# A change to a kernel

A Trainium2 kernel in Tile. Each change is traced through the code before it is run; then its result is given, and at the end why.

## The inputs

From the reference program:

~~~python
D_MODEL = 1024
BATCH = 1
SEQ = 512
DEPTH = 2
GRID_W = 64
CTX_LEN = 256
N_MIXERS = 2
N_SSD_LAYERS = (DEPTH + N_MIXERS - 1) // N_MIXERS
N_GM_LAYERS = DEPTH // N_MIXERS
N_MOD = 9
MACARON_W = 0.5
EPS = 1e-6
FFN_DIM = 2816
SSD_INNER = 2 * D_MODEL
SSD_HEAD_DIM = 64
SSD_HEADS = SSD_INNER // SSD_HEAD_DIM
SSD_GROUPS = 8
SSD_HPG = SSD_HEADS // SSD_GROUPS
SSD_STATE = 128
SSD_CONV = 5
SSD_CHUNK = 128
SSD_CONV_DIM = SSD_INNER + 2 * SSD_GROUPS * SSD_STATE
SSD_PROJ = SSD_INNER + SSD_CONV_DIM + 2 * SSD_HEADS
GM_CHUNK = 128
GM_INNER = 2 * D_MODEL
GM_GROUPS = 8
GM_GROUP_DIM = GM_INNER // GM_GROUPS
kernel_name = 'hybrid_ssd_gmlp_macaron_dit_block'
_first_inputs = setup_inputs
_narrow_inputs = setup_inputs
~~~

The reference program's inputs, by name, type and shape:

~~~text
x: float32 [1, 512, 1024]
c: float32 [1, 1024]
ctx: float32 [1, 256, 1024]
c_ctx: float32 [1024]
ada_w: float32 [2, 1024, 9216]
ada_b: float32 [2, 9216]
norm_g: float32 [2, 6, 1024]
ffn_w_in: float32 [2, 2, 1024, 5632]
ffn_w_out: float32 [2, 2, 2816, 1024]
ssd_w_in: float32 [1, 1024, 6208]
ssd_conv_w: float32 [1, 5, 4096]
ssd_conv_b: float32 [1, 4096]
ssd_dt_bias: float32 [1, 2, 32]
ssd_A_log: float32 [1, 2, 32]
ssd_D: float32 [1, 32]
ssd_norm_g: float32 [1, 2048]
ssd_w_out: float32 [1, 2048, 1024]
gm_w_in: float32 [1, 1024, 4096]
gm_v_g: float32 [1, 2048]
gm_v_b: float32 [1, 2048]
gm_w_s: float32 [1, 8, 128, 128]
gm_b_s: float32 [1, 8, 128]
gm_w_out: float32 [1, 2048, 1024]
~~~

## The kernel

This version passes the check below.

~~~python
import math
from contextlib import ExitStack, contextmanager
from itertools import chain, cycle, repeat
import concourse.bass as bass
import concourse.tile as tile
from concourse import mybir
F32 = mybir.dt.float32
F32R = mybir.dt.float32r
AF = mybir.ActivationFunctionType
ALU = mybir.AluOpType
PSUM = bass.MemoryType.PSUM
DRAM = bass.MemoryType.DRAM
D = 1024
SEQ = 512
CTX = 256
KC = 8
NT = 4
NTC = 2
FF = 2816
NFP = FF // 128
EPS = 1e-6
NG = 8
def f32(ap):
    return ap.bitcast(F32)
def build(tc, I, out, upto=99):
    nc = tc.nc
    es = ExitStack()
    V, S, G, T, Q = nc.vector, nc.scalar, nc.gpsimd, nc.tensor, nc.sync
    def pool(name, bufs=1, space=None, stack=None, side="left"):
        kw = {"side": side} if space is None else {"space": space}
        if space is not DRAM:
            kw["reuse_waits"] = "tile"
        return (stack or es).enter_context(tc.tile_pool(name=name, bufs=bufs, **kw))
    const = pool("const")
    up = pool("up")
    rawp = pool("rawp")
    wp = pool("wp")
    smp = pool("smp")
    psp = pool("psp", 8, PSUM)
    drp = pool("drp", 1, DRAM)
    cnt = [0]
    def nm(s):
        cnt[0] += 1
        return f"{s}_{cnt[0]}"
    def ps_tile(tag="ps", bufs=4):
        return psp.tile([128, 512], F32, tag=tag, name=nm("ps"), bufs=bufs)
    chp = pool("chp")
    def ja(shape=(128, 1024)):
        return chp.tile(list(shape), F32, tag="ja", name=nm("ja"), bufs=3)
    def ub(shape=(128, 1024)):
        return chp.tile(list(shape), F32, tag="ub", name=nm("ub"), bufs=2)
    def sm(n=1):
        return smp.tile([128, n], F32, tag=f"sm{n}", name=nm("sm"), bufs=12)
    NW = 8
    ring = [None]
    def extra_w(p, n, first=()):
        ring[0] = chain(first, cycle([(wp, "w", NW)] * NW + [(p, "w2", n)] * n))
    def w_tile(shape=(128, 1024)):
        p, tag, n = next(ring[0])
        return p.tile(list(shape), F32R, tag=tag, name=nm("w"), bufs=n)
    raws = [None]
    def extra_raw(p, n):
        raws[0] = cycle([(rawp, "raw", 3)] * 3 + [(p, "raw2", n)] * n)
    extra_raw(None, 0)
    def raw_tile(shape=(128, 1024)):
        p, tag, n = next(raws[0])
        return p.tile(list(shape), F32, tag=tag, name=nm("raw"), bufs=n)
    def split(src, h, l, eng=None):
        S.copy(out=h, in_=src)
        (eng or V).tensor_tensor(out=l, in0=src, in1=f32(h), op=ALU.subtract)
    def load_w(dram, shape=(128, 1024), eng=None):
        r = raw_tile(shape)
        Q.dma_start(out=r, in_=dram)
        h, l = w_tile(shape), w_tile(shape)
        split(r, h, l, eng)
        return h, l
    def mm(o, a, b, start, stop):
        T.matmul(o, a, b, start=start, stop=stop)
    sc = const.tile([128, D], F32, name="sc")
    Q.dma_start(out=sc, in_=I["c"].to_broadcast([128, D]))
    S.activation(sc, sc, AF.Silu)
    ident = const.tile([128, 128], F32, name="ident")
    S.dma_start(out=ident, in_=I["consts"][:, :128])
    cols = const.tile([128, 240], F32, name="cols")
    S.dma_start(out=cols, in_=I["cols"])
    ada_b = cols[:, 0:144].rearrange("p (l f) -> p l f", l=2)
    norm_g = cols[:, 144:240].rearrange("p (l s k) -> p l s k", l=2, s=6)
    neghalf = const.tile([128, 2], F32, name="neghalf")
    V.memset(neghalf[:, 0:1], -0.5)
    V.memset(neghalf[:, 1:2], EPS * D)
    nhalf, epsd = neghalf[:, 0:1], neghalf[:, 1:2]
    def load_x(src, stack):
        xp = pool(nm("xp"), stack=stack, side="right")
        ts = [xp.tile([128, D], F32, tag=f"x{t}", name=nm("x")) for t in range(NT)]
        for t in range(NT):
            Q.dma_start(out=ts[t], in_=src[t])
        return ts
    mods = const.tile([128, 2, 72], F32, name="mods")
    modc = const.tile([128, 40], F32, name="modc")
    pre = const.tile([128, 2, 3, 2, 8], F32, name="pre")
    prec = const.tile([128, 2, 2, 8], F32, name="prec")
    gates = const.tile([128, 8], F32, name="gates")
    gcol = const.tile([128, 8], F32, name="gcol")
    uh = up.tile([128, KC, SEQ], F32R, name="uh")
    ul = up.tile([128, KC, SEQ], F32R, name="ul")
    scc_box = [None]
    def ada_tile(l, f):
        r = raw_tile()
        Q.dma_start(out=r, in_=I["ada"][l, f])
        scc = scc_box[0]
        if l == 0 and f < 40 and scc is not None:
            j = ja()
            V.tensor_tensor_reduce(out=j, in0=r, in1=scc, op0=ALU.mult, op1=ALU.add, scale=1.0,
                                   scalar=0.0, accum_out=modc[:, f:f + 1])
        V.tensor_tensor_reduce(out=r, in0=r, in1=sc, op0=ALU.mult, op1=ALU.add, scale=1.0,
                               scalar=0.0, accum_out=mods[:, l, f:f + 1])
        if f % 8 == 7:
            m = f // 8
            fin_mod(l, m, mods[:, l], pre[:, l, m // 3])
            if l == 0 and f < 40 and scc is not None:
                fin_mod(l, m, modc, prec[:, m // 3])
    def fin_mod(l, m, md, dst):
        a = md[:, m * 8:m * 8 + 8]
        s = m // 3
        b = ada_b[:, l, m * 8:m * 8 + 8]
        if m % 3 == 0:
            V.tensor_tensor(out=dst[:, 1, :], in0=a, in1=b, op=ALU.add)
        elif m % 3 == 1:
            V.scalar_tensor_tensor(out=a, in0=a, scalar=1.0, in1=b, op0=ALU.add, op1=ALU.add)
            V.tensor_tensor(out=dst[:, 0, :], in0=a, in1=norm_g[:, l, 2 * s, :], op=ALU.mult)
        else:
            V.tensor_tensor(out=a, in0=a, in1=b, op=ALU.add)
    bgq = [(0, f) for f in range(16, 72)] + [(1, f) for f in range(72)]
    bgpos = [0]
    def bg(n):
        for _ in range(n):
            if bgpos[0] < len(bgq):
                ada_tile(*bgq[bgpos[0]])
                bgpos[0] += 1
    def bg_until(l, m):
        while bgpos[0] + 16 < l * 72 + m * 8 + 8:
            bg(1)
    def gg_row(l, s, md, weight):
        m = 3 * s + 2
        gsb = smp.tile([128, 8], F32, tag="gsb", name=nm("gsb"), bufs=2)
        V.scalar_tensor_tensor(out=gsb, in0=md[:, m * 8:m * 8 + 8], scalar=weight * 32.0,
                               in1=norm_g[:, l, 2 * s + 1, :], op0=ALU.mult, op1=ALU.mult)
        pt = ps_tile()
        T.transpose(out=pt[:8, :128], in_=gsb, identity=ident)
        g8 = smp.tile([8, 128], F32, tag="g8", name=nm("g8"), bufs=2)
        V.tensor_copy(g8, pt[:8, :128])
        d = drp.tile([1, D], F32, name=nm("ggd"))
        Q.dma_start(out=d.rearrange("o (a b) -> (o a) b", a=8), in_=g8)
        row = chp.tile([128, D], F32, tag="row", name=nm("row"), bufs=1)
        Q.dma_start(out=row, in_=d.to_broadcast([128, D]))
        return row
    def post_norm(ps2, x, row, y_extra=None):
        junk = ja()
        ss = sm(2)
        for h in range(2):
            S.activation(junk[:, h * 512:(h + 1) * 512], ps2[h], AF.Square, accum_out=ss[:, h:h + 1])
        v = sm(2)
        G.tensor_tensor(out=v[:, 0:1], in0=ss[:, 0:1], in1=epsd, op=ALU.add)
        G.tensor_tensor(out=v[:, 1:2], in0=v[:, 0:1], in1=ss[:, 1:2], op=ALU.add)
        r = sm()
        G.tensor_tensor(out=r, in0=v[:, 1:2], in1=nhalf, op=ALU.pow)
        for h in range(2):
            hs = slice(h * 512, (h + 1) * 512)
            V.scalar_tensor_tensor(out=junk[:, hs], in0=ps2[h], scalar=r, in1=row[:, hs],
                                   op0=ALU.mult, op1=ALU.mult)
        V.tensor_tensor(out=x, in0=x, in1=junk, op=ALU.add)
        return junk
    def pre_norm(x, ab, dh, dl, t, xr=None):
        xr = ja() if xr is None else xr
        ss, v, r = sm(), sm(), sm()
        S.activation(xr, x, AF.Square, accum_out=ss)
        G.tensor_tensor(out=v, in0=ss, in1=epsd, op=ALU.add)
        G.tensor_tensor(out=r, in0=v, in1=nhalf, op=ALU.pow)
        V.tensor_scalar(xr, x, r, 32.0, op0=ALU.mult, op1=ALU.mult)
        return lambda: to_features(xr, ab, dh, dl, t)
    def to_features(xr, ab, dh, dl, t):
        u = ub((128, KC, 128))
        for q in range(2):
            pt = ps_tile("pb" if q else "ps")
            for k in range(4):
                kk = q * 4 + k
                T.transpose(out=pt[:, k * 128:(k + 1) * 128], in_=xr[:, kk * 128:(kk + 1) * 128], identity=ident)
            for k in range(4):
                kk = q * 4 + k
                pk = pt[:, k * 128:(k + 1) * 128]
                if k % 2:
                    V.tensor_scalar(u[:, kk, :], pk, ab[:, 0, kk:kk + 1], ab[:, 1, kk:kk + 1],
                                    op0=ALU.mult, op1=ALU.add)
                else:
                    S.activation(u[:, kk, :], pk, AF.Identity, scale=ab[:, 0, kk:kk + 1], bias=ab[:, 1, kk:kk + 1])
        ts = slice(t * 128, (t + 1) * 128)
        a = S.copy(out=dh[:, :, ts], in_=u)
        b = V.tensor_tensor(out=dl[:, :, ts], in0=u, in1=f32(dh[:, :, ts]), op=ALU.subtract)
        lasts[:] = [a.ins, b.ins]
    lasts = []
    @contextmanager
    def behind(on):
        with ExitStack() as st:
            for i in lasts if on else ():
                st.enter_context(tc.issue_after(i))
            yield
    def fm_mm(ps, w, uhh, ull, lo, hi):
        wh, wl = w
        wh3, wl3 = (z.rearrange("p (k m) -> p k m", k=KC) for z in (wh, wl))
        for k in range(KC):
            mm(ps, wh3[:, k], uhh[:, k, lo:hi], k == 0, False)
            mm(ps, wh3[:, k], ull[:, k, lo:hi], False, False)
            mm(ps, wl3[:, k], uhh[:, k, lo:hi], False, k == KC - 1)
    posts = []
    def out_gen(src, nch, wdram, toks, post, tail=4, bgn=0, spilled=False, banks=None, inter=None, now=99, slots=None):
        nt = len(toks)
        ps = [[ps_tile(banks or ("pb" if h else "ps")) for h in range(2)] for _ in toks]
        t0, ntok = toks[0] * 128, nt * 128
        def prep_h(cp):
            hh, hl = w_tile((128, 2, ntok)), w_tile((128, 2, ntok))
            if spilled and cp not in spilled:
                hs = raw_tile((128, 2, ntok))
                Q.dma_start(out=hs, in_=src[cp][:, :, t0:t0 + ntok])
            else:
                hs = src[cp][:, :, t0:t0 + ntok]
            split(hs, hh, hl)
            return hh, hl
        def mms(c, w, hx, t):
            (wh, wl), (hh, hl) = w, hx
            i = c % 2
            ts = slice(t * 128, (t + 1) * 128)
            first, last = c == 0, c == nch - 1
            for h in range(2):
                hs = slice(h * 512, (h + 1) * 512)
                mm(ps[t][h], hh[:, i, ts], wh[:, hs], first, False)
                mm(ps[t][h], hh[:, i, ts], wl[:, hs], False, False)
                mm(ps[t][h], hl[:, i, ts], wh[:, hs], False, last)
        held, pend = [], []
        for cp in range(nch // 2):
            if slots and 2 * cp == nch - tail:
                ring[0] = chain(slots, ring[0])
            hx = prep_h(cp)
            for i in range(2):
                c = 2 * cp + i
                w = load_w(wdram[c])
                if c >= nch - tail:
                    held.append((c, w, hx))
                    continue
                for t in range(nt):
                    mms(c, w, hx, t)
                if inter and c % 3 == 2:
                    inter.pop(0)()
                yield
            if 2 * cp < nch - tail:
                bg(bgn)
        for t in range(nt):
            for a in held:
                mms(*a, t)
            if now:
                pend.append(post(toks[t], ps[t]))
                if 0 < t <= now and pend[0]:
                    pend.pop(0)()
            else:
                posts.append(lambda t=t: pend.append(post(toks[t], ps[t])))
                posts.append(lambda: pend.pop(0)())
        if now:
            posts.extend(z for z in pend if z)
    def out_phase(*a, **k):
        for _ in out_gen(*a, **k):
            pass
    def ffn_in(wdram, uhh, ull, ntok, fpool, bgn, nhalf_pairs=2, inter=None, start=None):
        hts = []
        box = [None]
        half = ntok // 2
        def fin(f, pg, pu):
            nb = 1024 // ntok
            if f % nb == 0:
                box[0] = fpool.tile([128, nb, ntok], F32, tag="hT", name=nm("hT"), bufs=11)
            if f % 2 == 0:
                hts.append(box[0][:, f % nb:f % nb + 2, :])
            sil = fpool.tile([128, ntok], F32, tag="sil", name=nm("sil"), bufs=2)
            S.activation(sil, pg[:, :ntok], AF.Silu)
            V.tensor_tensor(out=hts[-1][:, f % 2, :], in0=pu[:, :ntok], in1=sil, op=ALU.mult)
        first = []
        if start:
            nhalf_pairs = len(start)
            for f, (pg, pu) in enumerate(start):
                fin(f, pg, pu)
        for f in range(0 if start else nhalf_pairs):
            first.append((load_w(wdram[2 * f]), load_w(wdram[2 * f + 1]), ps_tile(), ps_tile("pb")))
            for j in range(2):
                fm_mm(first[f][2 + j][:, :half], first[f][j], uhh, ull, 0, half)
                if posts and f + j:
                    posts.pop(0)()
        while posts and not inter:
            posts.pop(0)()
        for f in range(len(first)):
            for j in range(2):
                fm_mm(first[f][2 + j][:, half:ntok], first[f][j], uhh, ull, half, ntok)
            fin(f, *first[f][2:])
        for f in range(nhalf_pairs, NFP):
            with behind(first and f < nhalf_pairs + 2):
                pp = []
                for j in range(2):
                    w = load_w(wdram[2 * f + j])
                    p = ps_tile("pb" if j else "ps")
                    fm_mm(p[:, :ntok], w, uhh, ull, 0, ntok)
                    pp.append(p)
                fin(f, *pp)
                bg(bgn)
            if inter:
                inter.pop(0)()
        return hts
    ucstk = ExitStack()
    ucp = pool("ucp", stack=ucstk, side="right")
    uch = ucp.tile([128, KC, CTX], F32R, name="uch")
    ucl = ucp.tile([128, KC, CTX], F32R, name="ucl")
    xsp = [drp.tile([128, D], F32, name=f"xsp{t}") for t in range(NT)]
    xstk = ExitStack()
    xt = []
    done = [False]
    def dump():
        for t in range(NT):
            Q.dma_start(out=out[t * 128:(t + 1) * 128, :], in_=xt[t])
        done[0] = True
    def ssd(ph, posts):
        main = ExitStack()
        sp = pool("ssd", stack=main)
        extra_w(None, 0)
        cw = sp.tile([128, 32, 6], F32, name="cw")
        Q.dma_start(out=cw, in_=I["conv"].rearrange("p (a b) -> p a b", a=32))
        hcol = sp.tile([64, 2], F32, name="hcol")
        Q.dma_start(out=hcol, in_=I["hcol"])
        ngc = sp.tile([128, 16], F32, name="ngc")
        Q.dma_start(out=ngc, in_=I["ssd_ng"])
        drow = sp.tile([128, 32], F32, name="drow")
        Q.dma_start(out=drow, in_=I["ssd_D"].to_broadcast([128, 32]))
        mk = sp.tile([128, 5, 128], F32R, name="mk")
        mr_ = ja((128, 5, 128))
        Q.dma_start(out=mr_, in_=I["consts"].rearrange("p (a b) -> p a b", a=6)[:, 1:, :])
        S.copy(out=mk, in_=mr_)
        mle, mge, mgt, mlt, mone = (mk[:, i, :] for i in range(5))
        le, ge = f32(mle), f32(mge)
        eps256 = sp.tile([128, 1], F32, name="eps256")
        V.memset(eps256, EPS * 256)
        acol = sp.tile([64, 1], F32, name="acol")
        S.activation(acol, hcol[:, 1:2], AF.Exp)
        V.tensor_scalar(acol, acol, -1.0, None, op0=ALU.mult)
        def tl(shape, tag, bufs, dt=F32):
            return sp.tile(list(shape), dt, tag=tag, name=nm(tag), bufs=bufs)
        r = raw_tile((128, KC, 64))
        Q.dma_start(out=r, in_=I["ssd_wdt"].rearrange("p (k m) -> p k m", k=KC))
        wdh, wdl = w_tile((128, KC, 64)), w_tile((128, KC, 64))
        split(r, wdh, wdl)
        def steps_mm(hh, ll, n):
            ps = ps_tile()
            for k in range(KC):
                mm(ps[:64, :n], wdh[:, k], hh[:, k, :], k == 0, False)
                mm(ps[:64, :n], wdh[:, k], ll[:, k, :], False, False)
                mm(ps[:64, :n], wdl[:, k], hh[:, k, :], False, k == KC - 1)
            return ps
        def steps(ps, n, full):
            ncn = n // 128
            z = ja((128, 2, SEQ))
            w = ja((128, 2, SEQ))
            z0, z1, w0, w1 = z[:64, 0, :n], z[:64, 1, :n], w[:64, 0, :n], w[:64, 1, :n]
            V.tensor_scalar(z0, ps[:64, :n], hcol[:, 0:1], None, op0=ALU.add)
            V.scalar_tensor_tensor(out=z1, in0=z0, scalar=-1.0, in1=z0, op0=ALU.mult, op1=ALU.min)
            S.activation(z1, z1, AF.Exp)
            V.tensor_scalar(w0, z1, 2.0, None, op0=ALU.add)
            V.reciprocal(out=w0, in_=w0)
            V.tensor_tensor(out=z1, in0=z1, in1=w0, op=ALU.mult)
            V.tensor_tensor(out=w0, in0=z1, in1=z1, op=ALU.mult)
            V.tensor_scalar(w1, w0, 1.0 / 17, None, op0=ALU.mult)
            for d in (15, 13, 11, 9, 7, 5, 3):
                V.scalar_tensor_tensor(out=w1, in0=w1, scalar=1.0 / d, in1=w0, op0=ALU.add, op1=ALU.mult)
            V.scalar_tensor_tensor(out=w1, in0=w1, scalar=1.0, in1=z1, op0=ALU.add, op1=ALU.mult)
            V.tensor_scalar(z0, z0, 0.0, None, op0=ALU.max)
            V.scalar_tensor_tensor(out=z0, in0=w1, scalar=2.0, in1=z0, op0=ALU.mult, op1=ALU.add)
            V.tensor_scalar(z1, z0, acol, None, op0=ALU.mult)
            pt = ps_tile("pb")
            for c in range(ncn):
                T.transpose(out=pt[:, c * 64:c * 64 + 64], in_=z0[:, c * 128:(c + 1) * 128], identity=ident[:64, :64])
                T.transpose(out=pt[:, 256 + c * 64:320 + c * 64], in_=z1[:, c * 128:(c + 1) * 128],
                            identity=ident[:64, :64])
            f = "x" if full else "c"
            dt = tl((128, 2, ncn, 32), "dt" + f, 1)
            da = ub((128, 2, ncn, 32))
            S.copy(out=dt.rearrange("p a c h -> p c a h"),
                   in_=pt[:, :ncn * 64].rearrange("p (c a h) -> p c a h", c=ncn, a=2))
            S.copy(out=da.rearrange("p a c h -> p c a h"),
                   in_=pt[:, 256:256 + ncn * 64].rearrange("p (c a h) -> p c a h", c=ncn, a=2))
            dah = tl((128, 2, ncn, 32), "dah" + f, 1, F32R)
            dal = tl((128, 2, ncn, 32), "dal" + f, 1, F32R)
            split(da, dah, dal)
            m = ncn * 32
            p1, p2 = ps_tile("pb"), ps_tile("pb")
            def cum(o, mask, a):
                mm(o, mask, dah[:, a].rearrange("p c h -> p (c h)"), True, False)
                mm(o, mask, dal[:, a].rearrange("p c h -> p (c h)"), False, True)
            cum(p1[:, 0:m], mgt, 0)
            cum(p1[:, m:2 * m], mlt, 1)
            cum(p2[:, 0:m], mone, 0)
            cum(p2[:, m:2 * m], mone, 1)
            dec = tl((128, 2, ncn, 32), "dec" + f, 1)
            cd = tl((128, 2, ncn, 32), "cd" + f, 1)
            fl = "p a c h -> p (a c h)"
            ed = None
            if full:
                cum(p1[:, 2 * m:3 * m], mle, 0)
                cum(p1[:, 3 * m:4 * m], mge, 1)
                ed = tl((128, 2, ncn, 32), "ed" + f, 1)
                S.activation(ed.rearrange(fl), p1[:, 2 * m:4 * m], AF.Exp)
            S.activation(dec.rearrange(fl), p1[:, :2 * m], AF.Exp)
            S.activation(cd.rearrange(fl), p2[:, :2 * m], AF.Exp)
            V.tensor_tensor(out=dec, in0=dec, in1=dt, op=ALU.mult)
            return dict(dt=dt, dah=dah, dal=dal, dec=dec, cd=cd, ed=ed)
        def conv(ps, n, j, dst):
            acc = tl((128, SEQ), "acc", 2)[:, :n]
            S.activation(acc, ps[:, :n], AF.Copy, scale=cw[:, j, 2:3])
            for k in (1, 3, 0, 4):
                sh = k - 2
                lo, hi = max(0, -sh), min(n, n - sh)
                V.scalar_tensor_tensor(out=acc[:, lo:hi], in0=ps[:, lo + sh:hi + sh], scalar=cw[:, j, k:k + 1],
                                       in1=acc[:, lo:hi], op0=ALU.mult, op1=ALU.add)
            S.activation(dst, acc, AF.Silu, bias=cw[:, j, 5:6])
        def token_major(xa, xb, B, c):
            cs = slice(c * 128, (c + 1) * 128)
            pt = ps_tile("pb")
            for i, z in enumerate((xa, xb, B)):
                T.transpose(out=pt[:, i * 128:(i + 1) * 128], in_=z[:, cs], identity=ident)
            tok = tl((128, 384), "tok", 6)
            S.copy(out=tok, in_=pt[:, :384])
            return tok
        def hb(ap):
            return ap[:, :, None].to_broadcast([128, 4, 64])
        def v4(ap):
            return ap.rearrange("p (h q) -> p h q", h=4)
        def state(tok, st, c, g, dirs):
            gs = slice(4 * g, 4 * g + 4)
            xs = tl((128, 2, 256), "xs", 2)
            for d in dirs:
                V.tensor_tensor(out=v4(xs[:, d]), in0=v4(tok[:, :256]), in1=hb(st["dec"][:, d, c, gs]), op=ALU.mult)
            ps = ps_tile("pb")
            if len(dirs) == 2:
                mm(ps, tok[:, 256:384], xs.rearrange("p a b -> p (a b)"), True, True)
            else:
                mm(ps[:, dirs[0] * 256:dirs[0] * 256 + 256], tok[:, 256:384], xs[:, dirs[0]], True, True)
            return ps
        def step(dst, h, st, d, c, g, ps):
            gs = slice(4 * g, 4 * g + 4)
            V.tensor_tensor(out=v4(dst), in0=v4(h), in1=hb(st["cd"][:, d, c, gs]), op=ALU.mult)
            V.tensor_tensor(out=dst, in0=dst, in1=ps[:, d * 256:d * 256 + 256], op=ALU.add)
        WL = (G, V, V, V, V, G)
        class Grp:
            pass
        def stage_a(g):
            o = Grp()
            o.g = g
            o.cv, o.cvc, o.ex, o.pc, o.y, o.tok, o.sb = [None] * 4, [], [], {}, {}, {}, {}
            yield o
            wz = [load_w(I["ssd_z"][g, i], eng=WL[4 + i]) for i in range(2)]
            o.zs = ja((128, NT, 256))
            for tp in range(2):
                p = ps_tile()
                for ti in range(2):
                    t = 2 * tp + ti
                    ts = slice(t * 128, (t + 1) * 128)
                    q = p[:, ti * 256:ti * 256 + 256]
                    for k in range(KC):
                        zh, zl = (z.rearrange("p (k m) -> p k m", k=4)[:, k % 4] for z in wz[k // 4])
                        mm(q, uh[:, k, ts], zh, k == 0, False)
                        mm(q, uh[:, k, ts], zl, False, False)
                        mm(q, ul[:, k, ts], zh, False, k == KC - 1)
                S.activation(o.zs[:, 2 * tp:2 * tp + 2, :], p.rearrange("p (a b) -> p a b", a=2), AF.Silu)
                yield
            for j in (3, 0, 1, 2):
                w = load_w(I["ssd_w"][g, j], eng=WL[j])
                p = ps_tile()
                fm_mm(p, w, uh, ul, 0, SEQ)
                d = tl((128, SEQ), "cv" if j < 2 else "bc", 3 if j < 2 else 4)
                conv(p, SEQ, 4 * g + j, d)
                o.cv[j] = d
                if j < 3:
                    yield
                    p = ps_tile()
                    fm_mm(p[:, :CTX], w, uch, ucl, 0, CTX)
                    d = tl((128, CTX), "cvc", 3)
                    conv(p, CTX, 4 * g + j, d)
                    o.cvc.append(d)
                yield
        def decay(o, c):
            gs = slice(4 * o.g, 4 * o.g + 4)
            pe = ps_tile("pb")
            n = 0
            for d, (ml, mr) in enumerate(((mgt, le), (mlt, ge))):
                for part in ("dah", "dal"):
                    R = tl((128, 4, 128), "R", 4, F32R)
                    G.tensor_tensor(out=R, in0=mr[:, None, :].to_broadcast([128, 4, 128]),
                                    in1=f32(sx[part][:, d, c, gs])[:, :, None].to_broadcast([128, 4, 128]),
                                    op=ALU.mult)
                    mm(pe, ml, R.rearrange("p h i -> p (h i)"), n == 0, n == 3)
                    n += 1
            ex = tl((128, 4, 128), "ex", 5)
            S.activation(ex.rearrange("p h i -> p (h i)"), pe, AF.Exp)
            o.ex.append(ex)
        def ctx_tok(o):
            o.tks = [token_major(*o.cvc, c) for c in range(NTC)]
        def ctx_states(o):
            g = o.g
            hst_ = [ub((128, 2, 2, 256)) for _ in range(2)]
            def hst(c, d=None):
                a = hst_[c // 2][:, c % 2]
                return a.rearrange("p a b -> p (a b)") if d is None else a[:, d]
            o.hst = hst
            pss = [state(o.tks[c], sc_, c, g, (0, 1)) for c in range(NTC)]
            step(hst(0, 0), pss[0][:, :256], sc_, 0, 1, g, pss[1])
            step(hst(3, 1), pss[1][:, 256:], sc_, 1, 0, g, pss[0])
            o.yt = tl((128, 2, SEQ), "yt", 2)
        def lat_tok(o, c):
            o.tok[c] = token_major(o.cv[0], o.cv[1], o.cv[2], c)
        def lat_states(o, c):
            g, hst = o.g, o.hst
            dirs = (0,) if c == 0 else ((1,) if c == 3 else (0, 1))
            sb = o.sb[c] = state(o.tok[c], sx, c, g, dirs)
            if c == 3:
                step(hst(2, 1), hst(3, 1), sx, 1, 3, g, sb)
                return
            step(hst(c + 1, 0), hst(c, 0), sx, 0, c, g, sb)
            if c == 2:
                step(hst(1, 1), hst(2, 1), sx, 1, 2, g, sb)
                step(hst(0, 1), hst(1, 1), sx, 1, 1, g, o.sb[1])
        def s1(o, c):
            g = o.g
            cs = slice(c * 128, (c + 1) * 128)
            gs = slice(4 * g, 4 * g + 4)
            ex = o.ex[c]
            w1 = tl((128, 4, 128), "wm", 2)
            G.tensor_tensor(out=w1, in0=le[:, None, :].to_broadcast([128, 4, 128]),
                            in1=sx["dt"][:, 0, c, gs][:, :, None].to_broadcast([128, 4, 128]), op=ALU.mult)
            for h in range(4):
                V.scalar_tensor_tensor(out=w1[:, h], in0=ge, scalar=sx["dt"][:, 1, c, 4 * g + h:4 * g + h + 1],
                                       in1=w1[:, h], op0=ALU.mult, op1=ALU.add)
            pc = ps_tile("pb")
            mm(pc[:, 256:384], o.cv[2][:, cs], o.cv[3][:, cs], True, True)
            V.tensor_tensor(out=ex, in0=ex, in1=w1, op=ALU.mult)
            V.tensor_tensor(out=ex, in0=ex, in1=pc[:, None, 256:384].to_broadcast([128, 4, 128]), op=ALU.mult)
            o.pc[c] = pc
        def s2(o, c):
            g, tok, pd, ex = o.g, o.tok[c], o.pc[c], o.ex[c]
            cs = slice(c * 128, (c + 1) * 128)
            gs = slice(4 * g, 4 * g + 4)
            for h in range(4):
                mm(pd[:, h * 64:h * 64 + 64], ex[:, h, :], tok[:, h * 64:h * 64 + 64], True, True)
            po = ps_tile("pb")
            mm(po, o.cv[3][:, cs], o.hst(c), True, True)
            y1, y2 = tl((128, 256), "y", 6), tl((128, 256), "y", 6)
            y3 = tl((128, 256), "y3", 1)
            G.tensor_tensor(out=v4(y3), in0=v4(tok[:, :256]), in1=hb(drow[:, gs]), op=ALU.mult)
            V.tensor_tensor(out=v4(y1), in0=v4(po[:, :256]), in1=hb(sx["ed"][:, 0, c, gs]), op=ALU.mult)
            V.tensor_tensor(out=v4(y2), in0=v4(po[:, 256:]), in1=hb(sx["ed"][:, 1, c, gs]), op=ALU.mult)
            V.tensor_tensor(out=y1, in0=y1, in1=y2, op=ALU.add)
            V.tensor_tensor(out=y1, in0=y1, in1=pd[:, :256], op=ALU.add)
            V.tensor_tensor(out=y1, in0=y1, in1=y3, op=ALU.add)
            V.tensor_tensor(out=y1, in0=y1, in1=o.zs[:, c], op=ALU.mult)
            ss, v, rr = sm(), sm(), sm()
            S.activation(y2, y1, AF.Square, accum_out=ss)
            G.tensor_tensor(out=v, in0=ss, in1=eps256, op=ALU.add)
            G.tensor_tensor(out=rr, in0=v, in1=nhalf, op=ALU.pow)
            V.tensor_scalar(y1, y1, rr, 16.0, op0=ALU.mult, op1=ALU.mult)
            o.y[c] = y1
        def s3(o, c):
            cs = slice(c * 128, (c + 1) * 128)
            y1 = o.y[c]
            pt = ps_tile("pb")
            for i in range(2):
                T.transpose(out=pt[:, i * 128:i * 128 + 128], in_=y1[:, i * 128:i * 128 + 128], identity=ident)
            for i in range(2):
                S.activation(o.yt[:, i, cs], pt[:, i * 128:i * 128 + 128], AF.Copy,
                             scale=ngc[:, 2 * o.g + i:2 * o.g + i + 1])
        yts = [drp.tile([128, 2, SEQ], F32, name=nm("yts")) for _ in range(NG)]
        def group(o, fill, n, p):
            fill()
            if p:
                s3(p, 2)
            fill()
            if p:
                s2(p, 3)
            ctx_tok(o)
            fill()
            ctx_states(o)
            if n:
                decay(n, 0)
            lat_tok(o, 0)
            lat_tok(o, 3)
            fill()
            if p:
                finish(p)
            lat_states(o, 0)
            lat_states(o, 3)
            lat_tok(o, 1)
            lat_tok(o, 2)
            s1(o, 0)
            fill()
            lat_states(o, 1)
            lat_states(o, 2)
            s1(o, 1)
            fill()
            s2(o, 0)
            s1(o, 2)
            if n:
                decay(n, 1)
            fill()
            s2(o, 1)
            s1(o, 3)
            fill()
            s3(o, 0)
            s2(o, 2)
            if n:
                decay(n, 2)
            fill()
            s3(o, 1)
            if n:
                decay(n, 3)
        def finish(o):
            s3(o, 3)
            Q.dma_start(out=yts[o.g], in_=o.yt)
        px = steps_mm(uh, ul, SEQ)
        gen = stage_a(0)
        o = next(gen)
        next(gen)
        while posts:
            posts.pop(0)()
        next(gen)
        sx = steps(px, SEQ, True)
        sc_ = steps(steps_mm(uch, ucl, CTX), CTX, False)
        for c in range(NT):
            decay(o, c)
        for _ in gen:
            pass
        bg_until(0, 5)
        row = gg_row(0, 1, mods[:, 0], 1.0)
        def post1(t, ps2):
            return pre_norm(xt[t], pre[:, 0, 2], uh, ul, t, post_norm(ps2, xt[t], row))
        def out_proj(o):
            n1 = 12
            ps = [[ps_tile("ps") for h in range(2)] for t in range(2)]
            def prep_h(cp, lo, hi):
                shape = (128, 2, hi - lo)
                hh, hl = w_tile(shape), w_tile(shape)
                if cp == o.g:
                    hs = o.yt
                else:
                    hs = raw_tile(shape)
                    Q.dma_start(out=hs, in_=yts[cp][:, :, lo:hi])
                split(hs, hh, hl)
                return hh, hl
            def mms(c, w, hx, t, off, first, last):
                (wh, wl), (hh, hl) = w, hx
                i, ts = c % 2, slice(t * 128 - off, t * 128 - off + 128)
                for h in range(2):
                    hs = slice(h * 512, (h + 1) * 512)
                    mm(ps[t][h], hh[:, i, ts], wh[:, hs], c == first, False)
                    mm(ps[t][h], hh[:, i, ts], wl[:, hs], False, False)
                    mm(ps[t][h], hl[:, i, ts], wh[:, hs], False, c == last)
            for c in range(n1):
                if c % 2 == 0:
                    hx = prep_h(c // 2, 0, 256)
                w = load_w(I["ssd_out"][c])
                for t in (0, 1):
                    mms(c, w, hx, t, 0, 0, 15)
                yield
            ps += [[ps_tile("pb") for h in range(2)] for t in range(2)]
            for c in range(n1, 16):
                if c % 2 == 0:
                    hx = prep_h(c // 2, 0, SEQ)
                w = load_w(I["ssd_out"][c])
                for t in range(NT):
                    mms(c, w, hx, t, 0, 0 if t < 2 else n1, 15 if t < 2 else n1 - 1)
            yield
            pend = [post1(t, ps[t]) for t in (0, 1)]
            held = []
            for c in range(n1):
                if c == n1 - 6:
                    ring[0] = repeat((sw, "w2", 18))
                if c % 2 == 0:
                    hx = prep_h(c // 2, 256, SEQ)
                w = load_w(I["ssd_out"][c])
                if c >= n1 - 6:
                    held.append((c, w, hx))
                    continue
                for t in (2, 3):
                    mms(c, w, hx, t, 256, n1, n1 - 1)
                if c in (2, 4):
                    pend.pop(0)()
            for t in (2, 3):
                for a in held:
                    mms(*a, t, 256, n1, n1 - 1)
                posts.append(post1(t, ps[t]))
        prev = None
        for g in range(NG):
            if g + 1 < NG:
                gen = stage_a(g + 1)
                nxt = next(gen)
                group(o, lambda: next(gen, None), nxt, prev)
                for _ in gen:
                    pass
                prev, o = o, nxt
            else:
                ucstk.close()
                xt[:] = load_x(xsp, xstk)
                og = out_proj(o)
                def fill():
                    next(og)
                group(o, fill, None, prev)
                fill()
                s3(o, 2)
                s2(o, 3)
                for _ in range(2):
                    fill()
                finish(o)
                bg_until(0, 7)
                fill()
        main.close()
        sw = pool("ssdw", stack=ph)
        extra_raw(sw, 2)
        for _ in og:
            pass
        extra_raw(None, 0)
        if upto == 2:
            dump()
    def first_pairs(fpool, scc):
        def slot():
            return fpool.tile([128, D], F32, tag="hT", name=nm("st"), bufs=11)
        def ada(f):
            r = slot()
            Q.dma_start(out=r, in_=I["ada"][0, f])
            return r
        a0 = [ada(8), ada(0)]
        xt[:] = load_x([I["x"][t * 128:(t + 1) * 128, :] for t in range(NT)], xstk)
        xr = []
        for t in range(NT):
            z = slot()
            ss, v, r = sm(), sm(), sm()
            S.activation(z, xt[t], AF.Square, accum_out=ss)
            G.tensor_tensor(out=v, in0=ss, in1=epsd, op=ALU.add)
            G.tensor_tensor(out=r, in0=v, in1=nhalf, op=ALU.pow)
            V.tensor_scalar(z, xt[t], r, 32.0, op0=ALU.mult, op1=ALU.mult)
            xr.append(z)
        acc = [ps_tile("pb" if f % 2 else "ps") for f in range(6)]
        m0, p0 = mods[:, 0], pre[:, 0, 0]
        for k in range(KC):
            at = a0 if k == 0 else [ada(8 + k), ada(k)]
            for f, r in zip((8 + k, k), at):
                V.tensor_tensor_reduce(out=ub(), in0=r, in1=sc, op0=ALU.mult, op1=ALU.add, scale=1.0,
                                       scalar=0.0, accum_out=m0[:, f:f + 1])
                G.tensor_tensor(out=r, in0=r, in1=scc, op=ALU.mult)
                S.activation(r, r, AF.Copy, accum_out=modc[:, f:f + 1])
            a = m0[:, 8 + k:9 + k]
            gs, sh = p0[:, 0, k:k + 1], p0[:, 1, k:k + 1]
            V.scalar_tensor_tensor(out=a, in0=a, scalar=1.0, in1=ada_b[:, 0, 8 + k:9 + k], op0=ALU.add, op1=ALU.add)
            V.tensor_tensor(out=gs, in0=a, in1=norm_g[:, 0, 0, k:k + 1], op=ALU.mult)
            V.tensor_tensor(out=sh, in0=m0[:, k:k + 1], in1=ada_b[:, 0, k:k + 1], op=ALU.add)
            rw = raw_tile((128, 768))
            Q.dma_start(out=rw, in_=I["ffn_in0"][k])
            wh, wl = w_tile((128, 768)), w_tile((128, 768))
            split(rw, wh, wl)
            pt = ps_tile("pb" if k % 2 else "ps")
            for t in range(NT):
                T.transpose(out=pt[:, t * 128:(t + 1) * 128], in_=xr[t][:, k * 128:(k + 1) * 128], identity=ident)
            u = ja((128, SEQ))
            V.tensor_scalar(u, pt, gs, sh, op0=ALU.mult, op1=ALU.add)
            split(u, uh[:, k], ul[:, k])
            for f in range(6):
                fs = slice(f * 128, (f + 1) * 128)
                mm(acc[f], wh[:, fs], uh[:, k], k == 0, False)
                mm(acc[f], wh[:, fs], ul[:, k], False, False)
                mm(acc[f], wl[:, fs], uh[:, k], False, k == KC - 1)
        for m in range(2):
            fin_mod(0, m, modc, prec[:, 0])
        return [(acc[2 * f], acc[2 * f + 1]) for f in range(3)]
    with ExitStack() as ph:
        cp_ = pool("ctxp", stack=ph)
        extra_w(cp_, 3)
        fpool = pool("ffn", stack=ph)
        scc = cp_.tile([128, D], F32, name="scc")
        S.dma_start(out=scc, in_=I["c_ctx"].to_broadcast([128, D]))
        S.activation(scc, scc, AF.Silu)
        scc_box[0] = scc
        first = first_pairs(fpool, scc)
        hts = ffn_in(I["ffn_in"][0], uh, ul, SEQ, fpool, 2, start=first)
        bg_until(0, 4)
        row = gg_row(0, 0, mods[:, 0], 0.5)
        for t in range(NTC):
            x = ja()
            Q.dma_start(out=x, in_=I["ctx"][t * 128:(t + 1) * 128, :])
            pre_norm(x, prec[:, 0], uch, ucl, t)()
        def post0(t, ps2):
            j = post_norm(ps2, xt[t], row)
            Q.dma_start(out=xsp[t], in_=xt[t])
            return pre_norm(xt[t], pre[:, 0, 1], uh, ul, t, j)
        out_phase(hts, NFP, I["ffn_out"][0], range(NT), post0, tail=2, bgn=1, now=1)
        hts = ffn_in(I["ffn_in"][0], uch, ucl, CTX, fpool, 0, 0, posts)
        xstk.close()
        ctx_t = [ub() for _ in range(NTC)]
        for t in range(NTC):
            Q.dma_start(out=ctx_t[t], in_=I["ctx"][t * 128:(t + 1) * 128, :])
        rowc = gg_row(0, 0, modc, 0.5)
        def postc(t, ps2):
            return pre_norm(ctx_t[t], prec[:, 1], uch, ucl, t, post_norm(ps2, ctx_t[t], rowc))
        out_phase(hts, NFP, I["ffn_out"][0], range(NTC), postc, tail=2, now=0)
    with ExitStack() as ph:
        ssd(ph, posts)
    def ffn(l, s, nxt, last=False):
        with ExitStack() as ph:
            fpool = pool(nm("ffn"), stack=ph)
            extra_w(fpool, 8)
            hts = ffn_in(I["ffn_in"][2 * l + s // 2], uh, ul, SEQ, fpool, 2)
            bg_until(l, 3 * s + 2)
            if nxt is not None:
                bg_until(nxt[0], 3 * nxt[1] + 1)
            row = gg_row(l, s, mods[:, l], 0.5)
            def post(t, ps2):
                j = post_norm(ps2, xt[t], row)
                if nxt is not None:
                    return pre_norm(xt[t], pre[:, nxt[0], nxt[1]], uh, ul, t, j)
                if last:
                    Q.dma_start(out=out[t * 128:(t + 1) * 128, :], in_=xt[t])
            hs, w2 = (fpool, "hT", 11), (fpool, "w2", 8)
            out_phase(hts, NFP, I["ffn_out"][2 * l + s // 2], range(NT), post, tail=6, bgn=1, now=2,
                      slots=[hs] * 8 + [w2] * 8 + [hs] * 2)
    def gmlp():
        with ExitStack() as ph:
            hp = pool("gmh", stack=ph)
            main = ExitStack()
            gp = pool("gm", stack=main)
            extra_w(gp, 1)
            def tl(shape, tag, bufs, dt=F32):
                return gp.tile(list(shape), dt, tag=tag, name=nm(tag), bufs=bufs)
            wst = tl((128, NG, 128), "wst", 1)
            Q.dma_start(out=wst, in_=I["gm_ws"].rearrange("p (g i) -> p g i", g=NG))
            bsr = tl((128, NG, 128), "bsr", 1)
            Q.dma_start(out=bsr, in_=I["gm_bs"].to_broadcast([128, D]).rearrange("p (g i) -> p g i", g=NG))
            gv = tl((128, NT, 2 * D), "gv", 1)
            epsl = tl((128, 1), "epsl", 1)
            V.memset(epsl, EPS * 2048)
            sums = tl((128, NT, 4), "sums", 1)
            for fb in range(4):
                ps = [ps_tile("pb" if (fb if fb else t) % 2 else "ps") for t in range(NT)]
                wk = [None] * 4
                for ts4, kp in [(x, k) for x in (((0, 1), (2, 3)) if fb == 0 else (range(NT),)) for k in range(4)]:
                    if wk[kp] is None:
                        wk[kp] = load_w(I["gm_v"][fb, kp])
                    if kp == 0 and ts4[0] == 2:
                        while posts:
                            posts.pop(0)()
                    wh, wl = wk[kp]
                    for i in range(2):
                        k = 2 * kp + i
                        a, b = wh[:, i * 512:(i + 1) * 512], wl[:, i * 512:(i + 1) * 512]
                        for t in ts4:
                            ts = slice(t * 128, (t + 1) * 128)
                            mm(ps[t], uh[:, k, ts], a, k == 0, False)
                            mm(ps[t], uh[:, k, ts], b, False, False)
                            mm(ps[t], ul[:, k, ts], a, False, k == KC - 1)
                    if kp in (0, 2) and fb == 0 and ts4[0] == 0:
                        posts.pop(0)()
                for t in range(NT):
                    S.activation(gv[:, t, fb * 512:(fb + 1) * 512], ps[t], AF.Gelu_apprx_tanh,
                                 accum_out=sums[:, t, fb:fb + 1])
                bg(4)
            mr = []
            for t in range(NT):
                mu, ss = sm(), sm(2)
                V.tensor_reduce(out=mu, in_=sums[:, t], op=ALU.add, axis=mybir.AxisListType.X)
                V.tensor_scalar(mu, mu, -1.0 / 2048, None, op0=ALU.mult)
                for h in range(2):
                    j = ub()
                    S.activation(j, gv[:, t, h * D:(h + 1) * D], AF.Square, bias=mu, accum_out=ss[:, h:h + 1])
                v, r = sm(2), sm()
                G.tensor_tensor(out=v[:, 0:1], in0=ss[:, 0:1], in1=epsl, op=ALU.add)
                G.tensor_tensor(out=v[:, 1:2], in0=v[:, 0:1], in1=ss[:, 1:2], op=ALU.add)
                G.tensor_tensor(out=r, in0=v[:, 1:2], in1=nhalf, op=ALU.pow)
                V.tensor_scalar(r, r, math.sqrt(2048.0), None, op0=ALU.mult)
                mr.append((mu, r))
            for h in range(2):
                vgb = []
                for nme in ("gm_vg", "gm_vb"):
                    r = ja()
                    Q.dma_start(out=r, in_=I[nme][:, h * D:(h + 1) * D].to_broadcast([128, D]))
                    vgb.append(r)
                for t in range(NT):
                    a = gv[:, t, h * D:(h + 1) * D]
                    V.tensor_scalar(a, a, *mr[t], op0=ALU.add, op1=ALU.mult)
                    V.tensor_tensor(out=a, in0=a, in1=vgb[0], op=ALU.mult)
                    V.tensor_tensor(out=a, in0=a, in1=vgb[1], op=ALU.add)
            hts = []
            for f in range(16):
                w = load_w(I["gm_u"][f])
                p = ps_tile()
                fm_mm(p, w, uh, ul, 0, SEQ)
                gu = tl((128, SEQ), "gu", 2)
                S.activation(gu, p, AF.Gelu_apprx_tanh)
                q = ps_tile("pb")
                for c in range(NT):
                    mm(q[:, c * 128:(c + 1) * 128], gv[:, c, f * 128:(f + 1) * 128], wst[:, f // 2, :], True, True)
                if f % 2 == 0:
                    hts.append(hp.tile([128, 2, SEQ], F32, tag="hT", name=nm("hT"), bufs=8))
                o = hts[-1][:, f % 2, :]
                o3 = o.rearrange("p (c i) -> p c i", c=NT)
                V.tensor_tensor(out=o3, in0=q.rearrange("p (c i) -> p c i", c=NT),
                                in1=bsr[:, f // 2, None, :].to_broadcast([128, NT, 128]), op=ALU.add)
                V.tensor_tensor(out=o, in0=o, in1=gu, op=ALU.mult)
                bg(2)
            bg_until(1, 7)
            row = gg_row(1, 1, mods[:, 1], 1.0)
            def post(t, ps2):
                return pre_norm(xt[t], pre[:, 1, 2], uh, ul, t, post_norm(ps2, xt[t], row))
            main.close()
            gw = pool("gmw", stack=ph)
            extra_w(gw, 12)
            hs, w2 = (hp, "hT", 8), (gw, "w2", 12)
            out_phase(hts, 16, I["gm_out"], range(NT), post, tail=6, bgn=1, now=2, slots=[hs] * 5 + [w2] * 12 + [hs])
    steps_ = [lambda: ffn(0, 2, (1, 0)), lambda: ffn(1, 0, (1, 1)), gmlp, lambda: ffn(1, 2, None, True)]
    for i, f in enumerate(steps_):
        if upto >= 3 + i:
            f()
            if upto == 3 + i:
                dump()
    xstk.close()
    es.close()
def consts():
    import numpy as np
    i = np.arange(128)
    t, j = i[:, None], i[None, :]
    m = [t == j, t <= j, t >= j, t > j, t < j, t >= 0 * j]
    return np.concatenate([np.broadcast_to(z, (128, 128)) for z in m], 1).astype(np.float32)
def layout(inputs):
    import numpy as np
    A = {k: np.asarray(v) for k, v in inputs.items()}
    c = np.ascontiguousarray
    R = {}
    R["x"] = A["x"].reshape(SEQ, D)
    R["c"] = A["c"].reshape(1, D)
    R["ctx"] = A["ctx"].reshape(CTX, D)
    R["c_ctx"] = A["c_ctx"].reshape(1, D)
    R["consts"] = consts()
    R["ada"] = A["ada_w"].transpose(0, 2, 1).reshape(2, 72, 128, D)
    R["cols"] = np.concatenate([
        A["ada_b"].reshape(2 * 72, 128).T,
        A["norm_g"].reshape(2 * 6 * 8, 128).T,
    ], 1)
    w = A["ffn_w_in"].reshape(4, KC, 128, 2, NFP, 128)
    R["ffn_in"] = w.transpose(0, 4, 3, 2, 1, 5).reshape(4, 2 * NFP, 128, KC * 128)
    R["ffn_in0"] = w[0].transpose(0, 1, 3, 2, 4)[:, :, :3].reshape(KC, 128, 768)
    R["ffn_out"] = A["ffn_w_out"].reshape(4, NFP, 128, D)
    w = A["ssd_w_in"][0].reshape(KC, 128, -1)
    xbc = w[:, :, 2048:6144]
    xs = xbc[:, :, :2048].reshape(KC, 128, NG, 2, 128)
    bb = xbc[:, :, 2048:3072].reshape(KC, 128, NG, 1, 128)
    cc = xbc[:, :, 3072:].reshape(KC, 128, NG, 1, 128)
    R["ssd_w"] = np.concatenate([xs, bb, cc], 3).transpose(2, 3, 1, 0, 4).reshape(NG, 4, 128, KC * 128)
    z = w[:, :, :2048].reshape(2, 4, 128, NG, 256)
    R["ssd_z"] = z.transpose(3, 0, 2, 1, 4).reshape(NG, 2, 128, 1024)
    R["ssd_wdt"] = w[:, :, 6144:].transpose(1, 0, 2).reshape(128, KC * 64)
    cv = np.concatenate([A["ssd_conv_w"][0], A["ssd_conv_b"]], 0)
    cx = cv[:, :2048].reshape(6, NG, 2, 128)
    cb = cv[:, 2048:3072].reshape(6, NG, 1, 128)
    cc = cv[:, 3072:].reshape(6, NG, 1, 128)
    R["conv"] = np.concatenate([cx, cb, cc], 2).transpose(3, 1, 2, 0).reshape(128, 32 * 6)
    R["hcol"] = np.stack([A["ssd_dt_bias"][0].reshape(64), A["ssd_A_log"][0].reshape(64)], 1)
    R["ssd_ng"] = A["ssd_norm_g"][0].reshape(16, 128).T
    R["ssd_D"] = A["ssd_D"].reshape(1, 32)
    R["ssd_out"] = A["ssd_w_out"][0].reshape(16, 128, D)
    w = A["gm_w_in"][0].reshape(KC, 128, 2, 2048)
    R["gm_u"] = w[:, :, 0].reshape(KC, 128, 16, 128).transpose(2, 1, 0, 3).reshape(16, 128, D)
    R["gm_v"] = w[:, :, 1].reshape(4, 2, 128, 4, 512).transpose(3, 0, 2, 1, 4).reshape(4, 4, 128, D)
    R["gm_vg"] = A["gm_v_g"].reshape(1, 2048)
    R["gm_vb"] = A["gm_v_b"].reshape(1, 2048)
    R["gm_ws"] = A["gm_w_s"][0].transpose(2, 0, 1).reshape(128, NG * 128)
    R["gm_bs"] = A["gm_b_s"].reshape(1, NG * 128)
    R["gm_out"] = A["gm_w_out"][0].reshape(16, 128, D)
    return {k: c(v) for k, v in R.items()}
def program(arrays, upto=99):
    import concourse.bacc as _bacc
    nc = _bacc.Bacc("TRN2", target_bir_lowering=False, num_devices=1)
    I = {k: nc.dram_tensor(f"in_{k}", v.shape, mybir.dt.from_np(v.dtype), kind="ExternalInput").ap()
         for k, v in arrays.items()}
    out = nc.dram_tensor("out_0", (SEQ, D), F32, kind="ExternalOutput").ap()
    with tile.TileContext(nc) as tc:
        build(tc, I, out, upto)
    return nc
def kernel(**inputs):
    from concourse.bass_utils import run_bass_kernel_spmd
    arrays = layout(inputs)
    nc = program(arrays)
    r = run_bass_kernel_spmd(nc, [{f"in_{k}": v for k, v in arrays.items()}], core_ids=[0])
    return r.results[0]["out_0"].reshape(1, SEQ, D)
~~~

## The check

Each version is built for the chip and then run in the instruction-level simulator with its race detector on. The run must end, and the outputs must be finite and agree with the reference within bounds. A version can fail by a data race, a semaphore race, a deadlock, NaN or inf, wrong values, a read of memory that it has not written, or a refusal by the build. The simulator fills memory that was never written with NaN and refuses most reads of bytes that still belong to an earlier tile. Tile gives a tile its slot at its first write; tiles of one tag take their slots in the order in which the code first writes them, while other ready work may be reordered; a deadlock over slots is found when the kernel is built.

## Change 1, to the kernel above

~~~diff
--- before.py
+++ after.py
@@ -256,15 +256,10 @@
         for t in range(nt):
             for a in held:
                 mms(*a, t)
-            if now:
-                pend.append(post(toks[t], ps[t]))
-                if 0 < t <= now and pend[0]:
-                    pend.pop(0)()
-            else:
-                posts.append(lambda t=t: pend.append(post(toks[t], ps[t])))
-                posts.append(lambda: pend.pop(0)())
-        if now:
-            posts.extend(z for z in pend if z)
+            pend.append(post(toks[t], ps[t]))
+            if 0 < t <= now and pend[0]:
+                pend.pop(0)()
+        posts.extend(z for z in pend if z)
     def out_phase(*a, **k):
         for _ in out_gen(*a, **k):
             pass
@@ -361,9 +356,7 @@
             return ps
         def steps(ps, n, full):
             ncn = n // 128
-            z = ja((128, 2, SEQ))
-            w = ja((128, 2, SEQ))
-            z0, z1, w0, w1 = z[:64, 0, :n], z[:64, 1, :n], w[:64, 0, :n], w[:64, 1, :n]
+            z0, z1, w0, w1 = (tl((128, SEQ), t, b)[:64, :n] for t, b in (("ex", 5), ("ex", 5), ("wm", 2), ("wm", 2)))
             V.tensor_scalar(z0, ps[:64, :n], hcol[:, 0:1], None, op0=ALU.add)
             V.scalar_tensor_tensor(out=z1, in0=z0, scalar=-1.0, in1=z0, op0=ALU.mult, op1=ALU.min)
             S.activation(z1, z1, AF.Exp)
@@ -629,10 +622,11 @@
         gen = stage_a(0)
         o = next(gen)
         next(gen)
-        while posts:
-            posts.pop(0)()
+        sx = steps(px, SEQ, True)
+        posts.pop(0)()
         next(gen)
-        sx = steps(px, SEQ, True)
+        posts.pop(0)()
+        next(gen)
         sc_ = steps(steps_mm(uch, ucl, CTX), CTX, False)
         for c in range(NT):
             decay(o, c)
@@ -808,7 +802,8 @@
         rowc = gg_row(0, 0, modc, 0.5)
         def postc(t, ps2):
             return pre_norm(ctx_t[t], prec[:, 1], uch, ucl, t, post_norm(ps2, ctx_t[t], rowc))
-        out_phase(hts, NFP, I["ffn_out"][0], range(NTC), postc, tail=2, now=0)
+        out_phase(hts, NFP, I["ffn_out"][0], range(NTC), postc, tail=4, now=0,
+                  slots=[(fpool, "hT", 11)] * 9 + [(cp_, "w2", 3)] * 3)
     with ExitStack() as ph:
         ssd(ph, posts)
     def ffn(l, s, nxt, last=False):
~~~

### Trace

1. The hunks in order.
 - `out_gen`: the `else` branch for `now=0`, which queued lambdas, is gone. `post` always runs in place and only its returned closures enter `posts`.
 - `steps`: `z0, z1, w0, w1` move from two `ja` tiles to tags `ex` (5 bufs) and `wm` (2 bufs) in pool `ssd`.
 - `ssd` start: `steps(px, SEQ, True)` moves ahead of the posts. Two single pops replace the `while`, and one more `next(gen)` is inserted.
 - Context `out_phase`: `tail` goes from 2 to 4, and `slots` lists 9 `hT` slots of `fpool` and 3 `w2` slots of `cp_`.

2. Hunk 1, other callers. With `now=1` or `now=2` the old code took the same three statements, so nothing differs. In the last ffn `post` returns None, and `pend[0]` and `if z` both guard that. With `now=0`, `0 < t <= now` is never true, so t=0 and t=1 leave two closures in `posts`.

3. Are there exactly two entries when `ssd` pops twice? The main `out_phase` (`now=1`, 4 tokens) appends four and pops one at t=1, leaving three. The context `ffn_in` receives `posts` as `inter`. `while posts and not inter` does not run, and `if inter: inter.pop(0)()` drains three over f=0,1,2 of 22 trips. The list is then empty, so the context phase makes it two. Both pops succeed and nothing remains.

4. What do the two closures hold across the end of the context phase? `post_norm` returns `junk = ja()`, and `pre_norm` uses it as `xr`. The closure is `to_features(xr, ab, dh, dl, t)`. It needs two `ja` tiles, A and B, plus `prec[:, 1]`, `uch` and `ucl`. `ja` lives in `chp` and `prec` in `const`; `uch`/`ucl` stay until `ucstk.close()` at the last group. None is in `ctxp` or `ffn`, which close first. `ctx_t` and `rowc` are read only inside `post`, now before the close.

5. Tag `ja`, 3 bufs, first-write order: A, B, `mr_`, `o.zs`. A and B are held until their pops. `mr_` takes the third slot, and `S.copy(out=mk, in_=mr_)` frees it. Must `o.zs` wait for A, whose last read comes later in the code? Slots come from a free pool. The passing version's order `mr_`, zs, A, B, `z`, `w`, with zs live into group 0, also cannot be a strict rotation: `z` would then wait on zs, whose reader `s2` needs `sx`. So `o.zs` takes the slot of `mr_`. With the old `z`, `w` in `ja`, three held slots would have blocked the moved `steps`; hunk 2 takes those two off the tag. The next `ja` is the zs of `stage_a(1)`, after A and B are read.

6. Hunk 2 shapes. `tl((128, SEQ), "ex", 5)` is 2 KiB per partition, equal to the `(128, 4, 128)` tile of `decay`; `wm` matches `s1` likewise. Buffer counts agree (5 and 2), so space does not grow. `[:64, :n]` gives the old shape starting at partition 0, so all two-input Vector operands share a start quadrant, as the Trainium skill's VectorE page wants. The generator's `t, b` are local to it. `tl` is defined above `steps`.

7. Initialisation. z0 is written by `V.tensor_scalar(z0, ps[:64, :n], ...)`, z1 by the next line, w0 by `V.tensor_scalar(w0, z1, 2.0, ...)`, w1 by the 1/17 scale, each before its read. The transposes read `z0[:, c*128:(c+1)*128]` for c below `ncn`, inside n. Nothing unwritten is read.

8. Tags `ex` and `wm` as a wait chain. `ex` order: sx z0, z1; sc_ z0, z1; then four decays. Six slots would be wanted by the second decay, but sx's pair is released by its transposes, which depend on no decay. For `wm`, sc_'s w0 waits for sx's w0, last read by the final polynomial step, on the same Vector chain. No cycle.

9. Hunk 3 order. After `o = next(gen)`, one `next` runs zs half tp=0, the second tp=1, the third j=3. In j=3 `if j < 3` is false, so only `uh`, `ul` are read. `steps_mm(uch, ucl, CTX)` and the j=0 use of `uch` come after both pops, which write token slices 0:128 and 128:256 of `uch`/`ucl`. All 256 columns are new when read. `for _ in gen` finishes the rest, and `decay` uses `sx`, already assigned.

10. Tag `ub`, 2 bufs: `ctx_t[0]`, `ctx_t[1]`, `da` of sx, `u`, `u`, `da` of sc_. `ctx_t[t]` is last read by `V.tensor_scalar(xr, x, r, 32.0, ...)` in `pre_norm`, which now runs in the context phase. Each later one is freed by its own split or copy. No cycle.

11. PSUM, 4 banks per tag. The context `out_gen` holds two `ps` and two `pb`, read by `post_norm` in place. Later, px is released by the first op of `steps`; the zs, feature and conv banks are each drained by their own ops. The moved `steps` has `pt`, `p1`, `p2` in `pb`, three of four, freed by `S.copy` and activations that wait on no closure.

12. Hunk 4 count. `nch=22`, `tail=4`, so the switch is at `2*cp == 18`, cp=9. The tiles drawn are hx 2, w18 2, w19 2, hx 2, w20 2, w21 2, which is 12 = 9 + 3. The `hT` ones are through w20's high half; the other three are in `w2`. `bufs` 11 and 3 match the earlier declarations, and all fit 4 KiB (an hx is 2×256×4 = 2 KiB).

13. Are nine `hT` slots free? In the context `ffn_in`, `nb = 1024 // 256 = 4`, so 22 values of f make six box tiles, each serving two cp. At cp=9 boxes 0 to 3 were last read by the splits of cp≤7. Boxes 4 and 5 remain, leaving 11 − 2 = 9. Nine tiles held to the end fit even before box 4 or 5 is freed. The main phase's `hT` tiles were read earlier. Exact, with no deadlock.

14. The three `w2` slots: earlier holders are weights or hx of c<18, whose `mms` are issued before the held ones and wait for none of them. `raw` tiles are freed at each split.

15. Accumulation. c<18 runs in order with `first` at c==0; the held c=18..21 follow per t with `last` at c==21. Each bank still has one starting matmul. The Trainium skill's PSUM page makes a starting matmul clear the bank's bits; each `ps[t][h]` is a full `[128, 512]` fp32 tile, one whole bank, so no other group shares it.

16. After the phase, `extra_w(None, 0)` rebuilds `ring[0]`, so no closed pool is drawn from. The pops load no weights.

17. Weighing. Nothing is left open. The riskiest accesses are `o.zs` on `ja` while A and B are pending, closed by `S.copy(out=mk, in_=mr_)` freeing a slot, and the nine held `hT` tiles, closed by `nb = 1024 // ntok` leaving two live boxes of eleven. The forecast is a pass; the remaining doubt is slot pressure.

Verdict before the run: it passes the check (chance of passing: 90 in 100).

### Result

The version passed the check.

## Why change 1 passed

A near version deadlocked:

~~~text
DeadlockException: Deadlock detected!
Tile ja_852_5014 (needed by I-5016, InstTensorScalarPtr from kernel.py::362) is waiting for a slot of tag 'ja' of pool 'chp' (bufs=3); all of that tag's slots are held by ja_817_4828, ja_824_4871, ja_850_4963.
Tile w_946_5566 (needed by I-5568, InstTensorCopy from kernel.py::69) is waiting for a slot of tag 'w' of pool 'wp' (bufs=8); all of that tag's slots are held by w_833_4914, w_834_4915, w_914_5340, w_915_5341, w_923_5412, w_924_5413, w_932_5484, w_933_5485.
[cut]
~~~

From that version to this one:

~~~diff
--- before.py
+++ after.py
@@ -357,7 +357,5 @@
         def steps(ps, n, full):
             ncn = n // 128
-            z = ja((128, 2, SEQ))
-            w = ja((128, 2, SEQ))
-            z0, z1, w0, w1 = z[:64, 0, :n], z[:64, 1, :n], w[:64, 0, :n], w[:64, 1, :n]
+            z0, z1, w0, w1 = (tl((128, SEQ), t, b)[:64, :n] for t, b in (("ex", 5), ("ex", 5), ("wm", 2), ("wm", 2)))
             V.tensor_scalar(z0, ps[:64, :n], hcol[:, 0:1], None, op0=ALU.add)
             V.scalar_tensor_tensor(out=z1, in0=z0, scalar=-1.0, in1=z0, op0=ALU.mult, op1=ALU.min)
~~~

The tightest place is tag `ja`, three slots. Both context closures keep a `ja` tile (`junk`, used as `xr`) until popped, and `o.zs` takes the slot that `S.copy(out=mk, in_=mr_)` frees. All three are then held when the moved `sx = steps(px, SEQ, True)` runs.

The near version still wrote `z = ja((128, 2, SEQ))` there. Its message names that tag with three holders, likely the two closure tiles and `o.zs`. `o.zs` is freed only after `s2`, which needs `sx`. A closure's tile is freed by transposes, whose second half writes a "pb" bank; the "pb" tiles of `steps` come earlier in code, and tiles of one tag are first written in code order (the stated rule). So `z` waits for readers queued behind itself. The `w` shortage is likely downstream.

The line `(("ex", 5), ("ex", 5), ("wm", 2), ("wm", 2))` takes `steps` off `ja`; `ex` and `wm` have no earlier holder. The kernel before the change could use `ja` because `while posts` emptied the closures before `steps`.

On a chip. No chip run of this version is shown, and a pass in the simulator leaves that open.

The trace in hindsight. The forecast was right. Step 5 decided it: it placed two closure tiles and `o.zs` in the three `ja` slots and said the old `z`, `w` "would have blocked the moved `steps`", which the near run confirms. It did not say why a closure's tile cannot be freed earlier: the order of the "pb" tiles. One detail of step 13 is false: the six box tiles do not each serve two `cp`, since 22 values of `f` make eleven `cp` and box 5 serves only `cp` 10; its count of two live boxes at `cp` 9 still holds. Recounted: three pops in the context `ffn_in`, then two entries; six `ex` tiles wanted by the second decay against five; twelve held tiles as nine plus three; two live boxes plus nine making eleven. Step 5's free-slot assumption for `o.zs` agrees with the near message. The pass settles the slot pressure that step 17 left.

To carry over. When a consumer of held tiles is moved later in the code, count the slots of their tag at every first write in between, and check whether the releasing instructions queue behind that write through another tag.
